# A change to a kernel

A Trainium2 kernel in Tile for eight cores. Each change is traced through the code before it is run; then its result is given, and at the end why.

## The inputs

From the reference program:

~~~python
D_MODEL = 1024
BATCH = 1
SEQ = 256
DEPTH = 2
N_MIXERS = 2
N_RG_LAYERS = (DEPTH + 1) // 2
N_AT_LAYERS = DEPTH // 2
NORM_EPS = 1e-6
LRU_WIDTH = D_MODEL
LRU_N_BLOCKS = 4
LRU_BLOCK_W = LRU_WIDTH // LRU_N_BLOCKS
CONV_WIDTH = 4
LRU_C = 8.0
A_MIN, A_MAX = 0.9, 0.999
ATT_WIDTH = D_MODEL
N_HEADS = 8
HEAD_DIM = ATT_WIDTH // N_HEADS
ROT_DIM = HEAD_DIM // 4
ROPE_THETA = 500000.0
MOBA_BLOCK = 256
MOBA_TOPK = 3
Q_CHUNK = 16
kernel_name = "hybrid_rglru_moba_gated"
_drawn_inputs = setup_float32
def setup_float32(seed: int = 0) -> dict:
    key = jax.random.key(0)
    ks = jax.random.split(key, 20)
    na, nb = N_RG_LAYERS, N_AT_LAYERS
    f32 = jnp.float32
    def nrm(k, shape, fan_in):
        return jax.random.normal(k, shape, f32) * (fan_in ** -0.5)
    a_c = jax.random.uniform(ks[9], (na, LRU_WIDTH), f32, A_MIN, A_MAX)
    a0 = a_c ** (1.0 / LRU_C)
    lam = jnp.log(a0) - jnp.log1p(-a0)
    return {
        "x": jax.random.normal(ks[0], (BATCH, SEQ, D_MODEL), f32),
        "rg_norm": 1.0 + 0.02 * jax.random.normal(ks[1], (na, D_MODEL), f32),
        "rg_w_in": nrm(ks[2], (na, D_MODEL, 2 * LRU_WIDTH), D_MODEL),
        "rg_conv_w": nrm(ks[3], (na, CONV_WIDTH, LRU_WIDTH), CONV_WIDTH),
        "rg_conv_b": 0.01 * jax.random.normal(ks[4], (na, LRU_WIDTH), f32),
        "rg_w_rgate": nrm(ks[5], (na, LRU_N_BLOCKS, LRU_BLOCK_W, LRU_BLOCK_W), LRU_BLOCK_W),
        "rg_b_rgate": 0.01 * jax.random.normal(ks[6], (na, LRU_N_BLOCKS, LRU_BLOCK_W), f32),
        "rg_w_igate": nrm(ks[7], (na, LRU_N_BLOCKS, LRU_BLOCK_W, LRU_BLOCK_W), LRU_BLOCK_W),
        "rg_b_igate": 0.01 * jax.random.normal(ks[8], (na, LRU_N_BLOCKS, LRU_BLOCK_W), f32),
        "rg_lambda": lam,
        "rg_w_out": nrm(ks[10], (na, LRU_WIDTH, D_MODEL), LRU_WIDTH),
        "at_norm": 1.0 + 0.02 * jax.random.normal(ks[11], (nb, D_MODEL), f32),
        "at_w_in": nrm(ks[12], (nb, D_MODEL, 4 * ATT_WIDTH), D_MODEL),
        "at_w_out": nrm(ks[13], (nb, ATT_WIDTH, D_MODEL), ATT_WIDTH),
        "final_norm": 1.0 + 0.02 * jax.random.normal(ks[14], (D_MODEL,), f32),
    }
def setup_float32(seed=0):
    import zlib
    import numpy as np
    out = dict(_drawn_inputs(seed))
    spreads = {}
    factors = {'rg_norm': 6.063,
     'rg_b_rgate': 8.0,
     'rg_b_igate': 8.0,
     'at_norm': 8.0,
     'final_norm': 2.879}
    for name, (base, spread) in spreads.items():
        noise = np.random.default_rng([zlib.crc32(name.encode()), seed]).standard_normal(out[name].shape)
        drawn = base * np.exp(spread * noise) if base else spread * noise
        out[name] = __import__('jax').numpy.asarray(drawn.astype(out[name].dtype))
    for name, factor in factors.items():
        out[name] = (out[name] * factor).astype(out[name].dtype)
    return out
def setup_inputs():
    return {k: jnp.asarray(v).astype(jnp.bfloat16) for k, v in setup_float32(0).items()}
~~~

## The kernel

This version passes the check below.

~~~python
import contextlib
import math
import numpy as np
import concourse.bass as bass
from concourse import mybir
AF = mybir.ActivationFunctionType
OP = mybir.AluOpType
AX = mybir.AxisListType
BF = mybir.dt.bfloat16
F32 = mybir.dt.float32
HF = mybir.dt.float16
ALL8 = ("core_a", "core_b", "hbm")
PAIR = ("core_a", "core_b")
def input_shard_spec():
    return {
        "rg_conv_w": (None, None, PAIR),
        "rg_conv_b": (None, PAIR),
        "rg_w_rgate": (None, PAIR, None, "hbm"),
        "rg_b_rgate": (None, PAIR, "hbm"),
        "rg_w_igate": (None, PAIR, None, "hbm"),
        "rg_b_igate": (None, PAIR, "hbm"),
        "rg_lambda": (None, ALL8),
        "rg_w_out": (None, None, ALL8),
        "at_norm": (None, ALL8),
        "at_w_out": (None, None, ALL8),
        "final_norm": (ALL8,),
    }
def rope_tables():
    pos = np.arange(256, dtype=np.float32)
    inv = np.float32(500000.0) ** (-np.arange(0, 32, 2, dtype=np.float32) / np.float32(32))
    ang = (pos[:, None] * inv[None, :]).astype(np.float32)
    c, s = np.cos(ang).T, np.sin(ang).T
    t = np.zeros((32, 512), np.float16)
    t[0:16, 0:256] = c
    t[16:32, 0:256] = c
    t[0:16, 256:512] = s
    t[16:32, 256:512] = s
    return t
def kernel(tc, ins, outs):
    nc = tc.nc
    out = outs[0]
    x = ins["x"]
    EPS = 1e-6
    ET = mybir.EngineType
    V, S, G, T = nc.vector, nc.scalar, nc.gpsimd, nc.tensor
    rope_d = nc.inline_tensor(rope_tables(), name="rope_tab")
    NLE = "natural_log_exp_and_others"
    EXPS = "exp_and_others"
    with (
        tc.sbuf_pool(name="sb", bufs=1) as sb,
        tc.psum_pool(name="ps", bufs=1) as pp,
        tc.manual_schedule(engines={ET.PE, ET.Activation, ET.DVE, ET.SP, ET.Pool}),
    ):
        def st(shape, dt, name):
            return sb.tile(shape, dt, name=name)
        def pt(shape, dt, name, bank):
            return pp.tile(shape, dt, name=name, tag=f"bank{bank}")
        zw = st([128, 512], BF, "zw")
        V.memset(zw[:], 0.0)
        win = ins["rg_w_in"][0].rearrange("(p k) c -> p k c", k=8)
        wa_src = ins["at_w_in"][0].rearrange("(k p) c -> p k c", p=128)
        xr = [st([128, 1024], BF, f"xr{t}") for t in range(2)]
        nc.sync.dma_start(out=xr[0][:], in_=x[0, 0:128])
        S.dma_start(out=xr[1][:], in_=x[0, 128:256])
        S.preload_act_table_set(NLE)
        lamc, bri, gatc = st([128, 1], BF, "lamc"), st([128, 2], BF, "bri"), st([128, 1], BF, "gatc")
        S.dma_start(out=lamc[:], in_=ins["rg_lambda"][0].unsqueeze(1))
        S.dma_start(out=bri[:, 0:1], in_=ins["rg_b_rgate"][0, 0].unsqueeze(1))
        S.dma_start(out=bri[:, 1:2], in_=ins["rg_b_igate"][0, 0].unsqueeze(1))
        onesb = st([128, 128], BF, "onesb")
        G.memset(onesb[:], 1.0)
        ident = st([128, 128], BF, "ident")
        G.affine_select(ident[:], onesb[:], pattern=[[-1, 128]], compare_op=OP.is_equal, fill=0.0, base=0, channel_multiplier=1)
        prmA = st([5, 256], BF, "prmA")
        gx = st([128, 8], BF, "gx")
        G.dma_start(out=gx[:], in_=ins["rg_norm"][0].rearrange("(p k) -> p k", k=8))
        G.dma_start(out=prmA[0:4, :], in_=ins["rg_conv_w"][0])
        G.dma_start(out=prmA[4:5, :], in_=ins["rg_conv_b"][:, :])
        def pair(shape, dt, name):
            return [st(shape, dt, f"{name}{t}") for t in range(2)]
        y = [st([128, 64], HF, f"y{i}") for i in range(4)]
        ye = pair([128, 8, 128], HF, "ye")
        x1g = [st([128, 64], HF, f"x1g{i}") for i in range(4)]
        x1e = pair([128, 8, 128], HF, "x1e")
        s1, s1e = st([128, 2], F32, "s1"), st([128, 8, 2], F32, "s1e")
        og, oe = pair([128, 128], HF, "og"), pair([128, 8, 128], HF, "oe")
        fin, fine = pair([128, 128], BF, "fin"), pair([128, 8, 128], BF, "fine")
        s3, s3e = pair([128, 1], F32, "s3"), pair([128, 8, 1], F32, "s3e")
        gfin = st([128, 128], BF, "gfin")
        shared = [b[:] for b in (*ye, *x1e, s1e, *oe, *fine, *s3e)]
        coll = contextlib.ExitStack()
        cc = coll.enter_context(tc.collective(replica_groups=[list(range(8))], shared_outs=shared, sems=15))
        onesf = st([128, 128], F32, "onesf")
        G.memset(onesf[:], 1.0)
        identf = st([128, 128], F32, "identf")
        G.affine_select(identf[:], onesf[:], pattern=[[-1, 128]], compare_op=OP.is_equal, fill=0.0, base=0, channel_multiplier=1)
        epst = st([128, 1], F32, "epst")
        G.memset(epst[:], EPS)
        xb = st([128, 2, 259], HF, "xb")
        G.memset(xb[:, :, 0:3], 0.0)
        pid = nc.sync.partition_id()
        wxb = [st([128, 4, 256], BF, f"wxb{h}") for h in range(2)]
        for h in range(2):
            nc.sync.dma_start(out=wxb[h][:], in_=win[:, 4 * h:4 * h + 4, bass.ds((pid // 2) * 256, 256)])
        wri = st([128, 2, 256], BF, "wri")
        nc.sync.dma_start(out=wri[:, :, 0:128], in_=ins["rg_w_rgate"][0, 0].rearrange("(j p) e -> p j e", p=128))
        nc.sync.dma_start(out=wri[:, :, 128:256], in_=ins["rg_w_igate"][0, 0].rearrange("(j p) e -> p j e", p=128))
        wg = st([128, 8, 128], BF, "wg")
        nc.sync.dma_start(out=wg[:], in_=win[:, :, bass.ds(pid * 128 + 1024, 128)])
        wo1 = st([128, 8, 128], BF, "wo1")
        nc.sync.dma_start(out=wo1[:], in_=ins["rg_w_out"][0].rearrange("(k p) d -> p k d", p=128))
        xc = st([128, 2, 128], BF, "xc")
        nc.sync.dma_start(out=xc[:], in_=x[0].rearrange("(t p) d -> p t d", p=128)[:, :, bass.ds(pid * 128, 128)])
        nc.sync.dma_start(out=gatc[:], in_=ins["at_norm"][0].unsqueeze(1))
        wa = [st([128, 8, 128], BF, f"wa{j}") for j in range(4)]
        wo2 = st([128, 8, 128], BF, "wo2")
        for j in (1, 0):
            nc.sync.dma_start(out=wa[j][:], in_=wa_src[:, :, bass.ds(pid * 128 + 1024 * j, 128)])
        ropet = st([32, 512], HF, "rope")
        nc.sync.dma_start(out=ropet[:], in_=rope_d[:, :])
        nc.sync.dma_start(out=wa[3][:], in_=wa_src[:, :, bass.ds(pid * 128 + 1024 * 3, 128)])
        nc.sync.dma_start(out=wa[2][:, 0:4, :], in_=wa_src[:, 0:4, bass.ds(pid * 128 + 1024 * 2, 128)])
        def warm(n, w=None, bank=7):
            dps = pt([128, 512], F32, "warm", bank)
            for _ in range(n):
                T.matmul(dps[:], zw[:, 0:128] if w is None else w, zw[:], start=True, stop=True)
        warm(5)
        xT = st([128, 8, 256], HF, "xT")
        ssq = st([128, 2], F32, "ssq")
        scr = [st([128, 1024], BF, f"scr{t}") for t in range(2)]
        xps = [pt([128, 4, 256], BF, "xTp0", 0), pt([128, 2, 256], BF, "xTp1", 1), pt([128, 2, 256], BF, "xTp2", 7)]
        def xslot(k):
            return xps[max(k // 2 - 1, 0)][:, k % (4 if k < 4 else 2), :]
        for k in range(8):
            T.transpose(xslot(k)[:, 0:128], xr[0][:, k::8], ident[:])
        gxf = st([128, 8], F32, "gxf")
        V.scalar_tensor_tensor(scr[0][:], xr[0][:], 1.0, xr[0][:], OP.mult, OP.mult, accum_out=ssq[:, 0:1])
        V.tensor_copy(gxf[:], gx[:])
        for k in range(8):
            T.transpose(xslot(k)[:, 128:256], xr[1][:, k::8], ident[:])
        S.activation(scr[1][:], xr[1][:], AF.Square, accum_out=ssq[:, 1:2])
        lnms = st([128, 2], F32, "lnms")
        rst1 = st([128, 2], F32, "rst1")
        S.activation(lnms[:], ssq[:], AF.Ln, bias=epst[:], scale=1.0 / 1024)
        S.activation(rst1[:], lnms[:], AF.Exp, scale=-0.5)
        pps = pt([128, 16], BF, "prmp", 6)
        T.transpose(pps[:, 0:5], prmA[:, 0:128], ident[0:5, 0:5])
        T.transpose(pps[:, 6:11], prmA[:, 128:256], ident[0:5, 0:5])
        prm = st([128, 2, 6], F32, "prm")
        for k in range(2):
            V.tensor_scalar(xT[:, k, :], xps[0][:, k, :], gxf[:, k:k + 1], None, OP.mult)
        V.tensor_tensor(xT[:, 2:4, :], xps[0][:, 2:4, :], gxf[:, 2:4].unsqueeze(2).broadcast_to([128, 2, 256]), OP.mult)
        V.tensor_copy(prm[:, 0, 0:5], pps[:, 0:5])
        V.tensor_copy(prm[:, 1, 0:5], pps[:, 6:11])
        V.tensor_tensor(xT[:, 4:6, :], xps[1][:, 0:2, :], gxf[:, 4:6].unsqueeze(2).broadcast_to([128, 2, 256]), OP.mult)
        for k in (6, 7):
            S.activation(xT[:, k, :], xps[2][:, k - 6, :], AF.Copy, scale=gxf[:, k:k + 1])
        lamf, gatf_ = st([128, 1], F32, "lamf"), st([128, 1], F32, "gatf")
        V.tensor_copy(lamf[:], lamc[:])
        lam = lamf[:]
        l4 = st([128, 4], F32, "l4")
        V.tensor_scalar(l4[:, 0:1], lam, -1.0, None, OP.mult)
        V.tensor_tensor(l4[:, 0:1], l4[:, 0:1], lam, OP.min)
        dgc = st([128, 2, 4, 128], HF, "dgc")
        for j in range(2):
            for tap in range(4):
                G.affine_select(dgc[:, j, tap, :], prm[:, j, tap:tap + 1].broadcast_to([128, 128]), pattern=[[-1, 128]], compare_op=OP.is_equal, fill=0.0, base=0, channel_multiplier=1)
        rbp = pt([128, 256], F32, "rB1p", 5)
        rB1 = st([128, 256], F32, "rB1")
        xbp = [pt([128, 256], F32, f"xbp{j}", 2 + j) for j in range(2)]
        for k in range(4):
            for j in range(2):
                T.matmul(xbp[j][:], wxb[0][:, k, j * 128:(j + 1) * 128], xT[:, k, :], start=(k == 0), stop=False)
            if k == 1:
                for t in range(2):
                    T.matmul(rbp[:, t * 128:(t + 1) * 128], rst1[:, t:t + 1].broadcast_to([128, 128]), identf[:], start=True, stop=True)
        S.activation(rB1[:], rbp[:], AF.Copy)
        for j in range(2):
            for n, k in enumerate((6, 7, 4, 5)):
                T.matmul(xbp[j][:], wxb[1][:, k - 4, j * 128:(j + 1) * 128], xT[:, k, :], start=False, stop=(n == 3))
        S.activation(l4[:, 1:2], l4[:, 0:1], AF.Exp)
        S.activation(l4[:, 2:3], l4[:, 1:2], AF.Ln, bias=1.0)
        S.preload_act_table_set(EXPS)
        for j in range(2):
            V.tensor_tensor(xb[:, j, 3:259], xbp[j][:], rB1[:], OP.mult)
        cl = st([128, 2], F32, "cl")
        V.scalar_tensor_tensor(l4[:, 3:4], lam, 0.0, l4[:, 2:3], OP.min, OP.subtract)
        V.tensor_scalar(cl[:, 0:1], l4[:, 3:4], 4.0, None, OP.mult)
        cvp = [pt([128, 256], F32, f"cvp{j}", j) for j in range(2)]
        xcv = st([128, 2, 256], HF, "xcv")
        for j in range(2):
            for tap in range(4):
                T.matmul(cvp[j][:], dgc[:, j, tap, :], xb[:, j, tap:tap + 256], start=(tap == 0), stop=(tap == 3))
        V.tensor_scalar(xcv[:, 0, :], cvp[0][:], prm[:, 0, 4:5], None, OP.add)
        V.tensor_scalar(xcv[:, 1, :], cvp[1][:], prm[:, 1, 4:5], None, OP.add)
        hb = st([128, 2], F32, "hb")
        V.tensor_scalar(hb[:], bri[:], 0.5, None, OP.mult)
        hv = V.partition_id() % 2
        gps = pt([128, 256], F32, "gps", 5)
        for k in range(4):
            T.matmul(gps[:], wg[:, k, :], xT[:, k, :], start=(k == 0), stop=False)
        gp = [pt([128, 256], F32, f"gate{gi}", 2 + gi) for gi in range(2)]
        for gi in range(2):
            for j in range(2):
                T.matmul(gp[gi][:], wri[:, j, gi * 128:(gi + 1) * 128], xcv[:, j, :], start=(j == 0), stop=(j == 1))
        for k in range(4, 8):
            T.matmul(gps[:], wg[:, k, :], xT[:, k, :], start=False, stop=(k == 7))
        tr = st([128, 256], F32, "tr")
        S.activation(tr[:], gp[0][:], AF.Tanh, bias=hb[:, 0:1], scale=0.5)
        ti = st([128, 256], F32, "ti")
        S.activation(ti[:], gp[1][:], AF.Tanh, bias=hb[:, 1:2], scale=0.5)
        a = st([128, 256], F32, "a")
        S.activation(a[:], tr[:], AF.Exp, bias=cl[:, 0:1], scale=cl[:, 0:1])
        gs = st([128, 256], F32, "gs")
        V.scalar_tensor_tensor(gs[:], gps[:], 0.5, rB1[:], OP.mult, OP.mult)
        tg = st([128, 256], F32, "tg")
        S.activation(tg[:], gs[:], AF.Tanh)
        S.preload_act_table_set("sqrt_and_others")
        V.tensor_scalar(a[:], a[:], 1.0, None, OP.min)
        a2 = st([128, 256], F32, "a2")
        V.tensor_tensor(a2[:], a[:], a[:], OP.mult)
        mu = st([128, 256], F32, "mu")
        S.activation(mu[:], a2[:], AF.Sqrt, bias=1.0, scale=-1.0)
        S.preload_act_table_set(NLE)
        xi = st([128, 256], F32, "xi")
        V.scalar_tensor_tensor(xi[:], ti[:], 1.0, xcv[:, bass.ds(hv, 1), :].rearrange("p o s -> p (o s)"), OP.add, OP.mult)
        sg = st([128, 256], F32, "sg")
        V.scalar_tensor_tensor(sg[:], tg[:], 1.0, gs[:], OP.add, OP.mult)
        fB = st([128, 256], F32, "fB")
        V.tensor_scalar(fB[:], rB1[:], 1.0, None, OP.min)
        fr, f2n = st([128, 2], F32, "fr"), st([128, 2], F32, "f2n")
        V.tensor_scalar(fr[:], rst1[:], 1.0, None, OP.min)
        V.scalar_tensor_tensor(f2n[:], fr[:], 1.0 / 1024, fr[:], OP.mult, OP.mult)
        V.tensor_copy(gatf_[:], gatc[:])
        gatf = gatf_[:]
        u = st([128, 256], F32, "u")
        V.scalar_tensor_tensor(u[:], xi[:], 0.5, mu[:], OP.mult, OP.mult)
        mask = st([128, 128], BF, "mask")
        zeros = st([128, 128], F32, "zeros")
        G.memset(zeros[:], 0.0)
        G.affine_select(mask[:], zeros[:], pattern=[[-1, 128]], compare_op=OP.is_ge, fill=-1e30, base=0, channel_multiplier=1)
        mask2 = st([128, 256], BF, "mask2")
        G.memset(mask2[:, 0:128], 0.0)
        G.affine_select(mask2[:, 128:256], zeros[:], pattern=[[1, 128]], compare_op=OP.is_ge, fill=-1e30, base=0, channel_multiplier=-1)
        rotm = st([32, 128], HF, "rotm")
        G.memset(rotm[:, 32:128], 0.0)
        G.memset(zeros[0:32, 0:16], -1.0)
        G.affine_select(rotm[:, 0:16], zeros[0:32, 0:16], pattern=[[-1, 16]], compare_op=OP.is_equal, fill=0.0, base=-16, channel_multiplier=1)
        G.affine_select(rotm[:, 16:32], onesf[0:32, 0:16], pattern=[[-1, 16]], compare_op=OP.is_equal, fill=0.0, base=0, channel_multiplier=1)
        nsem = [0]
        def xchg(dst, src):
            i = nsem[0]
            nsem[0] += 1
            inc = cc.remote_dma_broadcast_einops(dst, src[:], remote_sem=cc.sems[i], repeat="R p f -> S p R f")
            cc.wait_inc(cc.sems[i], inc, acquire=[dst])
        hs = st([128, 256], F32, "hscan")
        def scan(i):
            c = slice(i * 64, (i + 1) * 64)
            V.tensor_tensor_scan(hs[:, c], a[:, c], u[:, c], hs[:, i * 64 - 1:i * 64] if i else 0.0, OP.mult, OP.add)
        def gate_y(i):
            c = slice(i * 64, (i + 1) * 64)
            V.tensor_tensor(y[i][:], hs[:, c], sg[:, c], OP.mult)
            xchg(ye[i // 2][:, :, (i % 2) * 64:(i % 2) * 64 + 64], y[i])
        scan(0)
        gate_y(0)
        scan(1)
        scan(2)
        gate_y(1)
        scan(3)
        gate_y(2)
        gate_y(3)
        x1p = [pt([128, 64], F32, f"x1p{i}", (0, 1, 3, 5)[i]) for i in range(4)]
        for i in range(4):
            T.matmul(x1p[i][:], xc[:, i // 2, :], ident[:, (i % 2) * 64:(i % 2) * 64 + 64], start=True, stop=False)
        warm(14)
        sq = pair([128, 128], BF, "sq")
        sqp = pt([128, 2], F32, "sqp", 6)
        for i in range(4):
            for r in range(8):
                T.matmul(x1p[i][:], wo1[:, r, :], ye[i // 2][:, r, (i % 2) * 64:(i % 2) * 64 + 64], start=False, stop=(r == 7))
            V.scalar_tensor_tensor(x1g[i][:], x1p[i][:], gatf, fB[:, i * 64:i * 64 + 64], OP.mult, OP.mult)
            S.activation(sq[i // 2][:, (i % 2) * 64:(i % 2) * 64 + 64], x1p[i][:], AF.Square)
            xchg(x1e[i // 2][:, :, (i % 2) * 64:(i % 2) * 64 + 64], x1g[i])
        kq0 = pt([128, 2, 128], F32, "kq0", 1)
        k1p, q1p = pt([128, 128], F32, "k1p", 3), pt([128, 128], F32, "q1p", 4)
        def proj(dst, w, i):
            for r in range(8):
                T.matmul(dst, wa[w][:, r, :], x1e[i // 2][:, r, (i % 2) * 64:(i % 2) * 64 + 64], start=(r == 0), stop=(r == 7))
        proj(kq0[:, 1, 0:64], 1, 0)
        proj(kq0[:, 0, 0:64], 0, 0)
        for t in range(2):
            T.matmul(sqp[:, t:t + 1], sq[t][:], onesb[:, 0:1], start=True, stop=True)
        V.scalar_tensor_tensor(s1[:], sqp[:], 128.0 * EPS, f2n[:], OP.add, OP.mult)
        xchg(s1e[:], s1)
        V.memset(wa[2][:, 4, 0:1], 0.0)
        nc.sync.dma_start(out=wa[2][:, 4:8, :], in_=wa_src[:, 4:8, bass.ds(pid * 128 + 1024 * 2, 128)])
        V.memset(wo2[:, 0, 0:1], 0.0)
        nc.sync.dma_start(out=wo2[:], in_=ins["at_w_out"][0].rearrange("(k p) d -> p k d", p=128))
        nc.sync.dma_start(out=gfin[:], in_=ins["final_norm"][:].unsqueeze(0).broadcast_to([128, 128]))
        kqs0 = st([128, 2, 128], HF, "kqs0")
        k1s, q1s = st([128, 128], HF, "k1s"), st([128, 128], HF, "q1s")
        kqn = st([128, 4, 128], HF, "kqn")
        rp0 = pt([128, 2, 128], F32, "rp0", 5)
        rpk1, rpq1 = pt([128, 128], F32, "rpk1", 2), pt([128, 128], F32, "rpq1", 3)
        sA, sk1, sq1 = st([32, 2, 128], HF, "sA"), st([32, 128], HF, "sk1"), st([32, 128], HF, "sq1")
        g2p = pt([128, 256], F32, "g2p", 0)
        rb2p = pt([128, 256], F32, "rB2p", 6)
        ssq2, ln2, rst2f = (st([128, 2], F32, n) for n in ("ssq2", "ln2", "rst2f"))
        rB2 = st([128, 256], F32, "rB2")
        vp = [pt([128, 128], F32, f"vp{t}", (1, 6)[t]) for t in range(2)]
        gs2, gc2, e2, sg2 = (pair([128, 128], F32, n) for n in ("gs2", "gc2", "e2", "sg2"))
        rsi, ou = pair([128, 128], F32, "rsi"), pair([128, 128], F32, "ou")
        vs = st([128, 2, 128], HF, "vs")
        C4 = 128.0 ** -0.25
        def g2_mm(t, r0, r1):
            for r in range(r0, r1):
                T.matmul(g2p[:, t * 128:(t + 1) * 128], wa[3][:, r, :], x1e[t][:, r, :], start=(r == 0), stop=(r == 7))
        def v_mm(t):
            for r in range(8):
                T.matmul(vp[t][:], x1e[t][:, r, :], wa[2][:, r, :], start=(r == 0), stop=(r == 7))
        def v_out(t):
            S.activation(vs[:, t, :], vp[t][:], AF.Copy, scale=rst2f[:, t:t + 1])
        def rope(kq, sn, t, n):
            c, d = slice(t * 128, (t + 1) * 128), slice(256 + t * 128, 256 + (t + 1) * 128)
            cos, sin = ropet[:, c], ropet[:, d]
            if n == 2:
                cos, sin = (a_.unsqueeze(1).broadcast_to([32, 2, 128]) for a_ in (cos, sin))
            V.tensor_tensor(sn[:], kq[0:32], sin, OP.mult)
            V.tensor_tensor(kq[0:32], kq[0:32], cos, OP.mult)
        def rope_mm(dst, kq, sn):
            T.matmul(dst[:], ident[:], kq[:], start=True, stop=False)
            T.matmul(dst[:], rotm[:], sn[:], start=False, stop=True)
        def gate_in(t):
            V.tensor_tensor(gs2[t][:], g2p[:, t * 128:(t + 1) * 128], rB2[:, t * 128:(t + 1) * 128], OP.mult)
            G.tensor_scalar(gc2[t][:], gs2[t][:], -80.0, None, OP.max)
            S.activation(e2[t][:], gc2[t][:], AF.Exp, scale=-1.0)
            S.activation(e2[t][:], e2[t][:], AF.Ln, bias=1.0)
            S.activation(e2[t][:], e2[t][:], AF.Exp, scale=-1.0)
            G.tensor_tensor(sg2[t][:], gs2[t][:], e2[t][:], OP.mult)
        nm = pair([128, 1], HF, "nm")
        scp = [pt([128, 128 * (t + 1)], F32, f"sc{t}", (5, 4)[t]) for t in range(2)]
        stp = [pt([128, t + 1, 128], F32, f"st{t}", (7, 2)[t]) for t in range(2)]
        pT = [st([128, t + 1, 128], HF, f"pT{t}") for t in range(2)]
        rsp, op_ = [None, None], [None, None]
        def score_mm(t):
            n = 128 * (t + 1)
            q = kqn[:, 3 * t, :]
            T.matmul(scp[t][:], q, kqn[:, 1:2 + t, :], start=True, stop=False)
            T.matmul(scp[t][:, n - 128:n], ident[:], mask[:], start=False, stop=True)
            T.matmul(stp[t][:], ident[:], mask2[:, 256 - n:256], start=True, stop=False)
            for b in range(t + 1):
                T.matmul(stp[t][:, b, :], kqn[:, 1 + b, :], q, start=False, stop=False)
        def row_max(t):
            V.tensor_reduce(nm[t][:], scp[t][:], AX.X, OP.max, negate=True)
        def max_mm(t):
            i_ = ident[:].unsqueeze(1).broadcast_to([128, t + 1, 128])
            T.matmul(stp[t][:], nm[t][:].broadcast_to([128, 128]), i_, start=False, stop=True)
        def prob_exp(t):
            S.activation(pT[t][:], stp[t][:], AF.Exp)
        def pv_mm(t):
            rsp[t] = pt([128, 128], F32, f"rsp{t}", (0, 3)[t])
            op_[t] = pt([128, 128], F32, f"op{t}", (5, 4)[t])
            for b in range(t + 1):
                T.matmul(rsp[t][:], onesb[:], pT[t][:, b, :], start=(b == 0), stop=(b == t))
            for b in range(t + 1):
                T.matmul(op_[t][:], vs[:, b, :], pT[t][:, b, :], start=(b == 0), stop=(b == t))
        def o_out(t):
            V.reciprocal(rsi[t][:], rsp[t][:])
            V.tensor_tensor(ou[t][:], op_[t][:], sg2[t][:], OP.mult)
            V.tensor_tensor(og[t][:], ou[t][:], rsi[t][:], OP.mult)
            xchg(oe[t][:], og[t])
        proj(kq0[:, 1, 64:128], 1, 1)
        proj(kq0[:, 0, 64:128], 0, 1)
        S.activation(kqs0[:], kq0[:], AF.Copy)
        for i in (2, 3):
            proj(k1p[:, (i % 2) * 64:(i % 2) * 64 + 64], 1, i)
            proj(q1p[:, (i % 2) * 64:(i % 2) * 64 + 64], 0, i)
        V.tensor_reduce(ssq2[:], s1e[:].rearrange("p r t -> p t r"), AX.X, OP.add)
        S.activation(ln2[:], ssq2[:], AF.Ln)
        S.activation(rst2f[:], ln2[:], AF.Exp, scale=-0.5)
        S.activation(k1s[:], k1p[:], AF.Copy)
        S.activation(q1s[:], q1p[:], AF.Copy)
        rope(kqs0, sA, 0, 2)
        rope(k1s, sk1, 1, 1)
        rope(q1s, sq1, 1, 1)
        g2_mm(0, 0, 4)
        for t in range(2):
            T.matmul(rb2p[:, t * 128:(t + 1) * 128], rst2f[:, t:t + 1].broadcast_to([128, 128]), identf[:], start=True, stop=True)
        S.activation(rB2[:], rb2p[:], AF.Copy)
        rope_mm(rp0, kqs0, sA)
        rope_mm(rpk1, k1s, sk1)
        rope_mm(rpq1, q1s, sq1)
        V.scalar_tensor_tensor(kqn[:, 0:2, :], rp0[:], C4, rB2[:, 0:128].unsqueeze(1).broadcast_to([128, 2, 128]), OP.mult, OP.mult)
        V.scalar_tensor_tensor(kqn[:, 2, :], rpk1[:], C4, rB2[:, 128:256], OP.mult, OP.mult)
        V.scalar_tensor_tensor(kqn[:, 3, :], rpq1[:], C4, rB2[:, 128:256], OP.mult, OP.mult)
        g2_mm(0, 4, 8)
        score_mm(0)
        gate_in(0)
        row_max(0)
        g2_mm(1, 0, 8)
        score_mm(1)
        v_mm(0)
        v_out(0)
        max_mm(0)
        prob_exp(0)
        row_max(1)
        gate_in(1)
        v_mm(1)
        v_out(1)
        max_mm(1)
        pv_mm(0)
        prob_exp(1)
        o_out(0)
        pv_mm(1)
        o_out(1)
        x2p = [pt([128, 128], F32, f"x2p{t}", (1, 7)[t]) for t in range(2)]
        for t in range(2):
            T.matmul(x2p[t][:], ident[:], xc[:, t, :], start=True, stop=False)
            for r in range(8):
                T.matmul(x2p[t][:], ye[t][:, r, :], wo1[:, r, :], start=False, stop=False)
        for t in range(2):
            c = slice(t * 128, (t + 1) * 128)
            for r in range(8):
                T.matmul(x2p[t][:], oe[t][:, r, :], wo2[:, r, :], start=False, stop=(r == 7))
            V.tensor_tensor(fin[t][:], x2p[t][:], gfin[:], OP.mult)
            S.activation(scr[0][:, 0:128], x2p[t][:], AF.Square, accum_out=s3[t][:])
            xchg(fine[t][:], fin[t])
            xchg(s3e[t][:], s3[t])
        coll.close()
        ssq3, l3, r3 = (pair([128, 1], F32, n) for n in ("ssq3", "l3", "r3"))
        o = pair([128, 8, 128], BF, "o")
        def out_part(t, r, n, eng):
            V.tensor_scalar(o[t][:, r:r + n, :], fine[t][:, r:r + n, :], r3[t][:], None, OP.mult)
            eng.dma_start(out=out[0, t * 128:(t + 1) * 128, r * 128:(r + n) * 128], in_=o[t][:, r:r + n, :].rearrange("p r d -> p (r d)"))
        def rstd3(t):
            V.tensor_reduce(ssq3[t][:], s3e[t][:].rearrange("p r o -> p o r"), AX.X, OP.add)
            S.activation(l3[t][:], ssq3[t][:], AF.Ln, bias=epst[:], scale=1.0 / 1024)
            S.activation(r3[t][:], l3[t][:], AF.Exp, scale=-0.5)
        rstd3(0)
        out_part(0, 0, 4, nc.sync)
        rstd3(1)
        out_part(0, 4, 4, nc.sync)
        out_part(1, 0, 4, S)
        out_part(1, 4, 4, nc.sync)
~~~

## The check

Each version is built for the chip and then run in the instruction-level simulator with its race detector on. The run must end, and the outputs must be finite and agree with the reference within bounds. A version can fail by a data race, a semaphore race, a deadlock, NaN or inf, wrong values, a read of memory that it has not written, or a refusal by the build. The simulator fills memory that was never written with NaN and refuses most reads of bytes that still belong to an earlier tile. Tile gives a tile its slot at its first write; tiles of one tag take their slots in the order in which the code first writes them, while other ready work may be reordered; a deadlock over slots is found when the kernel is built.

## Change 1, to the kernel above

~~~diff
--- before.py
+++ after.py
@@ -242,11 +242,14 @@
         mask2 = st([128, 256], BF, "mask2")
         G.memset(mask2[:, 0:128], 0.0)
         G.affine_select(mask2[:, 128:256], zeros[:], pattern=[[1, 128]], compare_op=OP.is_ge, fill=-1e30, base=0, channel_multiplier=-1)
-        rotm = st([32, 128], HF, "rotm")
-        G.memset(rotm[:, 32:128], 0.0)
+        rotm = st([128, 128], HF, "rotm")
+        G.memset(rotm[:], 0.0)
         G.memset(zeros[0:32, 0:16], -1.0)
-        G.affine_select(rotm[:, 0:16], zeros[0:32, 0:16], pattern=[[-1, 16]], compare_op=OP.is_equal, fill=0.0, base=-16, channel_multiplier=1)
-        G.affine_select(rotm[:, 16:32], onesf[0:32, 0:16], pattern=[[-1, 16]], compare_op=OP.is_equal, fill=0.0, base=0, channel_multiplier=1)
+        G.affine_select(rotm[0:32, 0:16], zeros[0:32, 0:16], pattern=[[-1, 16]], compare_op=OP.is_equal, fill=0.0, base=-16, channel_multiplier=1)
+        G.affine_select(rotm[0:32, 16:32], onesf[0:32, 0:16], pattern=[[-1, 16]], compare_op=OP.is_equal, fill=0.0, base=0, channel_multiplier=1)
+        sA, sk1, sq1 = st([128, 2, 128], HF, "sA"), st([128, 128], HF, "sk1"), st([128, 128], HF, "sq1")
+        for b in (sA, sk1, sq1):
+            G.memset(b[:], 0.0)
         nsem = [0]
         def xchg(dst, src):
             i = nsem[0]
@@ -302,19 +305,18 @@
         kqn = st([128, 4, 128], HF, "kqn")
         rp0 = pt([128, 2, 128], F32, "rp0", 5)
         rpk1, rpq1 = pt([128, 128], F32, "rpk1", 2), pt([128, 128], F32, "rpq1", 3)
-        sA, sk1, sq1 = st([32, 2, 128], HF, "sA"), st([32, 128], HF, "sk1"), st([32, 128], HF, "sq1")
-        g2p = pt([128, 256], F32, "g2p", 0)
+        g2p = [pt([128, 128], F32, f"g2p{t}", t) for t in range(2)]
         rb2p = pt([128, 256], F32, "rB2p", 6)
         ssq2, ln2, rst2f = (st([128, 2], F32, n) for n in ("ssq2", "ln2", "rst2f"))
         rB2 = st([128, 256], F32, "rB2")
-        vp = [pt([128, 128], F32, f"vp{t}", (1, 6)[t]) for t in range(2)]
+        vp = [pt([128, 128], F32, f"vp{t}", (6, 3)[t]) for t in range(2)]
         gs2, gc2, e2, sg2 = (pair([128, 128], F32, n) for n in ("gs2", "gc2", "e2", "sg2"))
-        rsi, ou = pair([128, 128], F32, "rsi"), pair([128, 128], F32, "ou")
+        ou = pair([128, 128], F32, "ou")
         vs = st([128, 2, 128], HF, "vs")
         C4 = 128.0 ** -0.25
         def g2_mm(t, r0, r1):
             for r in range(r0, r1):
-                T.matmul(g2p[:, t * 128:(t + 1) * 128], wa[3][:, r, :], x1e[t][:, r, :], start=(r == 0), stop=(r == 7))
+                T.matmul(g2p[t][:], wa[3][:, r, :], x1e[t][:, r, :], start=(r == 0), stop=(r == 7))
         def v_mm(t):
             for r in range(8):
                 T.matmul(vp[t][:], x1e[t][:, r, :], wa[2][:, r, :], start=(r == 0), stop=(r == 7))
@@ -325,18 +327,19 @@
             cos, sin = ropet[:, c], ropet[:, d]
             if n == 2:
                 cos, sin = (a_.unsqueeze(1).broadcast_to([32, 2, 128]) for a_ in (cos, sin))
-            V.tensor_tensor(sn[:], kq[0:32], sin, OP.mult)
+            V.tensor_tensor(sn[0:32], kq[0:32], sin, OP.mult)
             V.tensor_tensor(kq[0:32], kq[0:32], cos, OP.mult)
         def rope_mm(dst, kq, sn):
             T.matmul(dst[:], ident[:], kq[:], start=True, stop=False)
             T.matmul(dst[:], rotm[:], sn[:], start=False, stop=True)
         def gate_in(t):
-            V.tensor_tensor(gs2[t][:], g2p[:, t * 128:(t + 1) * 128], rB2[:, t * 128:(t + 1) * 128], OP.mult)
-            G.tensor_scalar(gc2[t][:], gs2[t][:], -80.0, None, OP.max)
+            V.tensor_tensor(gs2[t][:], g2p[t][:], rB2[:, t * 128:(t + 1) * 128], OP.mult)
+            V.tensor_scalar(gc2[t][:], gs2[t][:], -80.0, None, OP.max)
             S.activation(e2[t][:], gc2[t][:], AF.Exp, scale=-1.0)
             S.activation(e2[t][:], e2[t][:], AF.Ln, bias=1.0)
             S.activation(e2[t][:], e2[t][:], AF.Exp, scale=-1.0)
-            G.tensor_tensor(sg2[t][:], gs2[t][:], e2[t][:], OP.mult)
+        def gate_out(t):
+            V.tensor_tensor(sg2[t][:], gs2[t][:], e2[t][:], OP.mult)
         nm = pair([128, 1], HF, "nm")
         scp = [pt([128, 128 * (t + 1)], F32, f"sc{t}", (5, 4)[t]) for t in range(2)]
         stp = [pt([128, t + 1, 128], F32, f"st{t}", (7, 2)[t]) for t in range(2)]
@@ -357,17 +360,24 @@
             T.matmul(stp[t][:], nm[t][:].broadcast_to([128, 128]), i_, start=False, stop=True)
         def prob_exp(t):
             S.activation(pT[t][:], stp[t][:], AF.Exp)
+        rs_col = [None, None]
+        rsi = pair([128, 1], BF, "rsi")
+        def rs_mm(t):
+            rs_col[t] = pt([128, 1], F32, f"rsc{t}", t)
+            for b in range(t + 1):
+                T.matmul(rs_col[t][:], pT[t][:, b, :], onesb[:, 0:1], start=(b == 0), stop=(b == t))
+            with nc.allow_low_precision(reason="reciprocal rounded once to bf16"):
+                V.reciprocal(rsi[t][:], rs_col[t][:])
+        def rb_mm(t):
+            rsp[t] = pt([128, 128], F32, f"rsp{t}", t)
+            T.matmul(rsp[t][:], rsi[t][:].broadcast_to([128, 128]), ident[:], start=True, stop=True)
         def pv_mm(t):
-            rsp[t] = pt([128, 128], F32, f"rsp{t}", (0, 3)[t])
             op_[t] = pt([128, 128], F32, f"op{t}", (5, 4)[t])
-            for b in range(t + 1):
-                T.matmul(rsp[t][:], onesb[:], pT[t][:, b, :], start=(b == 0), stop=(b == t))
             for b in range(t + 1):
                 T.matmul(op_[t][:], vs[:, b, :], pT[t][:, b, :], start=(b == 0), stop=(b == t))
         def o_out(t):
-            V.reciprocal(rsi[t][:], rsp[t][:])
             V.tensor_tensor(ou[t][:], op_[t][:], sg2[t][:], OP.mult)
-            V.tensor_tensor(og[t][:], ou[t][:], rsi[t][:], OP.mult)
+            V.tensor_tensor(og[t][:], ou[t][:], rsp[t][:], OP.mult)
             xchg(oe[t][:], og[t])
         proj(kq0[:, 1, 64:128], 1, 1)
         proj(kq0[:, 0, 64:128], 0, 1)
@@ -394,26 +404,33 @@
         V.scalar_tensor_tensor(kqn[:, 2, :], rpk1[:], C4, rB2[:, 128:256], OP.mult, OP.mult)
         V.scalar_tensor_tensor(kqn[:, 3, :], rpq1[:], C4, rB2[:, 128:256], OP.mult, OP.mult)
         g2_mm(0, 4, 8)
+        g2_mm(1, 0, 5)
         score_mm(0)
         gate_in(0)
         row_max(0)
-        g2_mm(1, 0, 8)
+        g2_mm(1, 5, 8)
         score_mm(1)
+        row_max(1)
+        gate_in(1)
+        max_mm(0)
+        prob_exp(0)
         v_mm(0)
         v_out(0)
-        max_mm(0)
-        prob_exp(0)
-        row_max(1)
-        gate_in(1)
+        max_mm(1)
         v_mm(1)
+        prob_exp(1)
         v_out(1)
-        max_mm(1)
+        rs_mm(0)
         pv_mm(0)
-        prob_exp(1)
+        rs_mm(1)
+        gate_out(0)
+        rb_mm(0)
         o_out(0)
+        gate_out(1)
+        rb_mm(1)
         pv_mm(1)
         o_out(1)
-        x2p = [pt([128, 128], F32, f"x2p{t}", (1, 7)[t]) for t in range(2)]
+        x2p = [pt([128, 128], F32, f"x2p{t}", (6, 7)[t]) for t in range(2)]
         for t in range(2):
             T.matmul(x2p[t][:], ident[:], xc[:, t, :], start=True, stop=False)
             for r in range(8):
~~~

### Trace

1. The hunks in order, without judgement.
- Hunk 1: `rotm` grows from [32,128] to [128,128] HF with a full `G.memset`. The two `affine_select` outputs become `rotm[0:32, ...]`. `sA`, `sk1`, `sq1` become 128-partition tiles, are declared earlier and are zeroed on Pool.
- Hunk 2: `g2p` becomes two tiles in banks 0 and 1. `vp` moves from banks (1,6) to (6,3). The old F32 `rsi` goes.
- Hunk 3: `rope` writes `sn[0:32]`. The clamp moves from Pool to Vector, and the sigmoid product moves to Vector as `gate_out`.
- Hunk 4: new `rs_mm` makes a [128,1] row sum in bank t and a bf16 reciprocal. New `rb_mm` broadcasts it into `rsp` in bank t. `pv_mm` loses the row sum, and `o_out` multiplies by `rsp`.
- Hunk 5: the call order changes, and `x2p` moves from banks (1,7) to (6,7).

2. Rotation matmul. `T.matmul(dst[:], rotm[:], sn[:], ...)` now contracts over 128 rows. Could rows 32 to 127 hold unwritten bytes? `G.memset(rotm[:], 0.0)` and `G.memset(b[:], 0.0)` for all three buffers cover every row. `rope` then writes rows 0 to 31 of `sn` on Vector. The extra rows contribute 0·0. For `sA`, `sn[0:32]` is [32,2,128], matching `kq[0:32]` and the broadcast `sin`. The bytes are written under the names that are read.

3. The order of those writes. The full `rotm` memset now overlaps both selects on Pool. The Trainium skill warns that consecutive Pool instructions do not order the eight cores against each other, but the overlap is on partitions 0 to 31. Each core serves its own 16 partitions in both instructions, and Tile records the WAW dependency as well. Pool memset to Vector write of `sA`, then to the PE read, are tracked dependencies with generated semaphores. Per-partition bytes are unchanged: 256 for `rotm`, 512 for `sA`, 256 for each of the others.

4. Name reuse. The loop variable `b` is rebound in Python, but `shared` used a comprehension and the later `b` loops set their own value. `sA`, `sk1`, `sq1` are no longer redeclared, so the `rope` calls use the zeroed tiles. No stale name remains.

5. Bank 0, in first-write order near the end: `x1p0`, `g2p0`, `rsc0`, `rsp0`. `x1p0` is last read by its Vector product and Scalar square, both far earlier in their queues. `g2p0` is written by `g2_mm(0,0,4)` and `g2_mm(0,4,8)`, and read by the Vector line for `gs2[0]`. `rsc0` needs that read done, and on the Vector queue it precedes `reciprocal(rsi[0])`. `rsp0` needs that reciprocal, which needs only `rs_mm(0)`. No cycle.

6. Bank 1: `x1p1`, `kq0`, `g2p1`, `rsc1`, `rsp1`. Is `kq0` free when `g2_mm(1,0,5)` starts? Its only reader is `S.activation(kqs0[:], kq0[:], AF.Copy)`, whose result already fed `rope_mm(rp0, ...)`, earlier on PE. The group for `g2p1` stays open across `score_mm(0)`: r=0 starts it, r=5..7 finish it. `score_mm(0)` writes banks 5 and 7, so no other start flag touches bank 1 meanwhile. `gate_in(1)` follows `g2_mm(1,5,8)`, so it reads a finished group.

7. Banks 2 to 5.
- Bank 2: `rpk1`, then `st1`, freed by the `kqn[:, 2, :]` product.
- Bank 3: `k1p`, `rpq1`, `vp1`. `rpq1` is read by the `kqn[:, 3, :]` product, which `score_mm(1)` on PE already required before `v_mm(1)`.
- Bank 4: `q1p`, `sc1`, `op1`. `op1` needs `row_max(1)`, which `max_mm(1)` needed earlier.
- Bank 5: `rp0`, `sc0`, `op0`. `op0` needs `row_max(0)`, already consumed by `max_mm(0)`.

8. Banks 6 and 7. Bank 6: `sqp`, `rB2p`, `vp0`, `x2p0`. `rB2p` is freed by the Scalar copy to `rB2`, and `vp0` by `v_out(0)`. Bank 7: the warm-up tile, `st0`, `x2p1`. `st0` is freed by `prob_exp(0)`, on which `rs_mm(0)` depends. First writes follow code order, with x2p0 before x2p1.

9. Can the three in-order queues block each other?
- PE after `score_mm(1)`: max0, v0, max1, v1, rs0, pv0, rs1, rb0, rb1, pv1, x2.
- Scalar: gate 0 functions, gate 1 functions, exp0, v_out0, exp1, v_out1.
- Vector: gs2/gc2 0, row_max0, row_max1, gs2/gc2 1, recip0, recip1, sg2[0], ou/og 0, sg2[1], ou/og 1.

The first trip: Vector's row_max1 needs `score_mm(1)`, which precedes `max_mm(0)` on PE and needs nothing later from Vector. Scalar's gate 1 functions need `gc2[1]`, also reachable. The middle: exp1 needs max1 only, and rs0 needs exp0. The last: og[0] needs rb0, which follows rs1 on PE. rs1 needs exp1, which needs no later Vector result. pv1 follows rb1, which needs recip1, already ahead of og[0] on Vector. Every edge points backwards.

10. The row-sum algebra. `stp` is keys × queries, since `kqn[:, 1 + b, :]` is stationary and `q` is moving. `T.matmul(rs_col[t][:], pT[t][:, b, :], onesb[:, 0:1], ...)` gives, per query partition, the sum over keys; t=0 has one block and t=1 has two. Then `rsi[t][:].broadcast_to([128, 128])` against `ident` gives out[m,q] = rsi[q] on every row. `op_` is head-dim × query, so the factor runs along the right axis.

11. Operand legality. `rsc` is F32 [128,1], and `sqp` was likewise filled by one-column matmuls. A step-0 stationary operand is an ordinary free-dimension step. `og` multiplies SBUF `ou` by PSUM `rsp`, one PSUM input. `ou` likewise has only `op_` in PSUM. `gc2` and `sg2` are SBUF-only on Vector. The bf16 reciprocal is wrapped in `nc.allow_low_precision(reason=...)`, which addresses a builder precision check directly. Whether that context accepts this call is not printed, so it remains a small uncertainty.

12. Values. The diagonal is unmasked and the max is subtracted, so each row sum includes a term near 1 and no reciprocal overflows. Rounding the reciprocal to bf16 costs at most about 2^-8 relative on one attention factor, comparable to the rounding of bf16 inputs. The clamp at -80 is kept, so `Exp` with scale -1 stays finite. Is each `e2` ready before `gate_out`? Its last Scalar write precedes `prob_exp(0)`, and Tile tracks the read.

13. Exchanges. The count stays at 4+4+1+2+4 = 15, equal to `sems=15`. `xchg(oe[t][:], og[t])` keeps its order, t=0 then t=1, so each semaphore keeps its buffer. Pool lost two operations per gate and no wait was removed.

14. Weighing. No fault was found. The riskiest new access is `rsp0` overwriting `rsc0` in bank 0. It is closed by `V.reciprocal(rsi[t][:], rs_col[t][:])`, whose result is the operand of the overwriting matmul. The residual doubt is the builder's handling of the bf16 reciprocal. The forecast is a pass.

Verdict before the run: it passes the check (chance of passing: 91 in 100).

### Result

The version deadlocked.

~~~text
concourse.bass_interp.DeadlockException: Deadlock detected!
Tile sq1_409 (needed by I-444, InstActivation from kernel.py::285) is waiting for a slot of tag 'sq1' (without tag= or offset=, a tile's tag is its name) of pool 'sb' (bufs=1); all of that tag's slots are held by sq1_364.
If the tiles on a line above must be live at the same time, raise bufs= for their tag or give some of them another tag.
Core 0, ins I-456, InstActivation from kernel.py::285 deadlocked waiting for instruction I-444, InstActivation from kernel.py::285 to start in instruction I-456
Core 0, ins I-479, InstMatmult from kernel.py::295 deadlocked waiting for instruction I-444, InstActivation from kernel.py::285 to complete in instruction I-479
Core 0, ins I-479, InstMatmult from kernel.py::295 deadlocked waiting for instruction I-456, InstActivation from kernel.py::285 to complete in instruction I-479
Core 0, ins I-480, InstTensorScalarPtr from kernel.py::296 deadlocked waiting for instruction I-479, InstMatmult from kernel.py::295 to complete in instruction I-480
Core 0, ins I-481, InstRemoteDMABroadcastHostgenTriggerAnt from kernel.py::257 deadlocked waiting for instruction I-480, InstTensorScalarPtr from kernel.py::296 to complete in instruction I-481
Core 0, ins I-482, InstRemoteWaitInc from kernel.py::258 deadlocked waiting for instruction I-481, InstRemoteDMABroadcastHostgenTriggerAnt from kernel.py::257 to complete in instruction I-482
Core 0, ins I-483, InstMemset from kernel.py::298 deadlocked waiting for instruction I-480, InstTensorScalarPtr from kernel.py::296 to start in instruction I-483
Core 0, ins I-484, InstDMACopy from kernel.py::299 deadlocked waiting for instruction I-483, InstMemset from kernel.py::298 to complete in instruction I-484
Core 0, ins I-485, InstMemset from kernel.py::300 deadlocked waiting for instruction I-483, InstMemset from kernel.py::298 to start in instruction I-485
Core 0, ins I-486, InstDMACopy from kernels/kernel.
~~~

## Trying a fix

The message says that tile sq1_409, first written by the activation I-444 at line 285, waits for the one slot of tag 'sq1', held by sq1_364. `sq = pair([128, 128], BF, "sq")` names its second tile "sq1", the name the change's early `st([128, 128], HF, "sq1")` also carries. Before, `sq[1]` was squared and read by the `sqp` matmul before `rope` first wrote the other tile. The new `G.memset(b[:], 0.0)` takes the slot first and holds it until `rope_mm(rpq1, q1s, sq1)`, which needs `rB2`-era exchanges behind I-479, the `sqp` matmul that needs I-444 and I-456. The printed message is cut at I-486. Both tiles must live together, so the zeroed one needs its own tag. "sA" and "sk1" collide with nothing printed.

~~~diff
--- before.py
+++ after.py
@@ -248,5 +248,5 @@
         G.affine_select(rotm[0:32, 0:16], zeros[0:32, 0:16], pattern=[[-1, 16]], compare_op=OP.is_equal, fill=0.0, base=-16, channel_multiplier=1)
         G.affine_select(rotm[0:32, 16:32], onesf[0:32, 0:16], pattern=[[-1, 16]], compare_op=OP.is_equal, fill=0.0, base=0, channel_multiplier=1)
-        sA, sk1, sq1 = st([128, 2, 128], HF, "sA"), st([128, 128], HF, "sk1"), st([128, 128], HF, "sq1")
+        sA, sk1, sq1 = st([128, 2, 128], HF, "sA"), st([128, 128], HF, "sk1"), st([128, 128], HF, "sinq1")
         for b in (sA, sk1, sq1):
             G.memset(b[:], 0.0)
~~~

With tag "sinq1" the early memset no longer holds the slot that the square of the third quarter needs, so I-444 can start and the chain behind it clears. The cost is 256 bytes more per partition, little beside the tiles printed. The remaining risk is a second fault behind the deadlock: the bf16 reciprocal or the new bank order. The bank orders recount without a cycle, so a pass is likely. Chance of passing: 90 in 100.

The patched version passed the check.

The pass confirms that a separate slot clears the deadlock; the patched version was not run on a chip. The patch cures the fault for the check and gives up only 256 bytes per partition. Renaming the `sq` pair would serve too. The words "needs `rB2`-era exchanges" stand for the exchange of `s1e`: `rope_mm(rpq1, q1s, sq1)` does not read `rB2`, but it queues on PE behind I-479 itself and behind the `rb2p` matmuls, which need `rst2f` and so `s1e`.

## Why change 1 failed

The rule comes from the message and the code: a tile without `tag=` or `offset=` takes its name as its tag, and `sb` has `bufs=1`, so the first write of the second tile of one name waits for the last use of the first. The wait can never end when that last use depends on the second tile's write, or, with the engines' order fixed by `manual_schedule` as here, queues behind something that does. In the passing kernel both `sq1` tiles existed too, but `rope` first wrote its tile after the squares had been consumed. In that order the wait for the shared slot could be met.

On a chip. The build stops while the instructions are being ordered, so no program exists and nothing reaches a chip.

The trace in hindsight. Step 4 went wrong. It asked only whether Python variables were rebound and closed with "No stale name remains." It assumed that a distinct variable means a distinct slot, and did not compare the string `"sq1"` with the strings that `pair` makes through `f"{name}{t}"`. Steps 5 to 8 sorted the PSUM tags by first write, but no step did so for the SBUF tags. Step 14 was therefore also wrong to call `rsp0` overwriting `rsc0` the riskiest new access.

Step 9's "Every edge points backwards" holds at most for the part after `score_mm(1)`; the cycle sits earlier, at the squares. Step 3's ordering of the Pool memset before the Vector write holds, but it does not bear on the slot. Step 13's count of 15 holds. The deadlocked run did not test the values of steps 10 to 12; the patched version keeps those lines and passed.

To carry over. When an allocation's first write moves earlier in a `bufs=1` pool, expand every generated tile name (such as `f"{name}{t}"`) and look for another tile with the same name whose span from first write to last read now meets that of the moved tile. Then check whether the last use of the tile written first depends on the other tile's first write, directly or through the queue of an engine whose order is fixed, as `manual_schedule` does here; if it does, the build deadlocks.
